# A change to a kernel

A Trainium2 kernel in raw Bass. Each change is traced through the code before it is run; then its result is given, and at the end why.

## The inputs

From the reference program:

~~~python
D_MODEL = 1024
BATCH = 1
SEQ = 512
DEPTH = 2
N_MIXERS = 2
N_MLA_LAYERS = (DEPTH + 1) // 2
N_DIFF_LAYERS = DEPTH // 2
MLA_NOPE = 128
MLA_ROPE = 64
MLA_V = 128
MLA_HEADS = D_MODEL // MLA_V
MLA_Q_LORA = 384
MLA_KV_LORA = 256
MLA_ROPE_THETA = 10000.0
DIFF_HEAD_DIM = 64
DIFF_HEADS = D_MODEL // (2 * DIFF_HEAD_DIM)
DIFF_ROT_DIM = DIFF_HEAD_DIM // 4
ROPE_THETA = 500000.0
D_FF = 4 * D_MODEL
Q_BLOCK = 128
DEEPNORM_ALPHA = (2 * DEPTH) ** 0.25
DEEPNORM_BETA = (8 * DEPTH) ** -0.25
LN_EPS = 1e-5
RMS_EPS = 1e-6
CHUNK = 64
FOX_HEADS = 8
FOX_HEAD_DIM = D_MODEL // FOX_HEADS
RET_HEADS = 4
RET_QK_DIM = D_MODEL // RET_HEADS
RET_V_DIM = 2 * D_MODEL // RET_HEADS
D_FF_2 = -(-8 * D_MODEL // (3 * 256)) * 256
ROPE_BASE = 10000.0
EPS = 1e-6
N_FOX_LAYERS = (DEPTH + 1) // 2
N_RET_LAYERS = DEPTH // 2
_drawn_inputs = setup_inputs
def setup_inputs(seed=0):
    out = dict(first_inputs(seed))
    for name, value in second_inputs(seed + 1).items():
        if name != "x":
            out[name + "_2"] = value
    return out
def setup_inputs(seed=0):
    import zlib
    import numpy as np
    out = dict(_drawn_inputs(seed))
    spreads = {}
    factors = {'mla_q_norm': 8.0,
     'mla_kv_norm': 8.0,
     'diff_lambda_q2': 8.0,
     'diff_subln': 5.651,
     'final_norm_2': 23.687,
     'norm_ffn_2': 2.692,
     'norm_mix_2': 2.89}
    for name, (base, spread) in spreads.items():
        noise = np.random.default_rng([zlib.crc32(name.encode()), seed]).standard_normal(out[name].shape)
        drawn = base * np.exp(spread * noise) if base else spread * noise
        out[name] = __import__('jax').numpy.asarray(drawn.astype(out[name].dtype))
    for name, factor in factors.items():
        out[name] = (out[name] * factor).astype(out[name].dtype)
    return out
~~~

## The kernel

This version passes the check below. Parts that the changes do not touch are left out, as marked.

~~~python
import math
from contextlib import ExitStack
import concourse.bass as bass
import numpy as np
from concourse import mybir
F32 = mybir.dt.float32
F32R = mybir.dt.float32r
I32 = mybir.dt.int32
ACT = mybir.ActivationFunctionType
ALU = mybir.AluOpType
AX = mybir.AxisListType.X
P = 128
T = 512
TT = T // P
D = 1024
KC = D // P
PAIRS = 4
NOPE, ROPE, MV = 128, 64, 128
QL, KVL = 384, 256
FF = 4096
G1 = FF // 256
# ... lines 22 to 27 left out
MLA_SCALE = (NOPE + ROPE) ** -0.5
DIFF_SCALE = 64 ** -0.5
FOX_SCALE = 128 ** -0.5
RET_SCALE = RDK ** -0.5
SLOT = 3 * 384 + 2 * 512
QUARTERS = 4
# ... lines 34 to 48 left out
def score_tiles(t):
    tiles = []
    for bank, places in DIFF_SCORES if t == "diff" else PLAIN_SCORES:
        end = len(tiles) + len(places)
# ... lines 53 to 67 left out
TAIL_BANK = {(which, n): 4 + n if which == 0 and n < 4 else n % 4 for which, n in TAIL}
TAIL_COUNT = {x: n + 1 for n, x in enumerate(TAIL)}
TAIL_FREE = {x: max([TAIL_COUNT[y] for y in TAIL[:at] if TAIL_BANK[y] == TAIL_BANK[x]], default=0) for at, x in enumerate(TAIL)}
TAIL_ADDS = ((0, 2, 1), (3,), (4, 5), (6, 7))
ROW_ADDS = ((0, 1), (2, 3), (4, 5), (6, 7))
def tiles_complete(groups):
    return [KC * (groups - 2) + TAIL_COUNT[1, 2 * tile + 1] for tile in range(TT)]
def rows_complete(groups):
    return [KC * (groups - 1) + 2 * tile + 2 for tile in range(TT)]
def halves_complete(groups):
    return [KC * (groups - 1) + TT + tile + 1 for tile in range(TT)]
RET_TAIL = [(0, 0), (0, 1), (0, 2), (1, 0), (1, 1), (0, 3), (1, 2), (1, 3)]
RET_COMPLETE = [RET_TAIL.index((1, tile)) + 1 for tile in range(TT)]
# ... lines 81 to 86 stand in the diff
    return 3 if head == HEADS - 1 else 7
def query_bank(t, p, j):
    if t == "mla":
        return (5, 4)[j] if p == 0 else 5
    return (0, 1)[j] if p == 0 else (5, 6)[j]
def key_bank(t, p, j):
    if t == "fox" and p == 0:
# ... lines 94 to 111 left out
def plan():
    units, blocks = [], []
    def unit(name, dmas=1):
        units.append((name, dmas))
    def done(name, *parts):
        blocks.extend((name, x) for x in parts)
# ... lines 118 to 125 left out
    def last_two(names):
        for which, n in TAIL:
            done(names[which], n)
    def relu_mlp(t):
        for g in range(G1 + 1):
            if g < G1:
                unit(f"{t}.u{g}"), done(f"{t}.u{g}", 0, 1)
            if g:
                unit(f"{t}.d{g - 1}")
            if 0 < g < G1 - 1:
# ... lines 136 to 148 stand in the diff
                unit(f"{t}.g{g}"), done(f"{t}.g{g}", 0, 1)
                unit(f"{t}.u{g}"), done(f"{t}.u{g}", 0, 1)
            if g:
                unit(f"{t}.d{g - 1}")
            if 0 < g < G2 - 1:
                done(f"{t}.d{g - 1}", *range(KC))
# ... lines 155 to 177 left out
NU = len(UNITS)
# ... lines 179 to 214 left out
def after(names, by=1):
# ... lines 216 to 219 left out
def memory(nc, ctx, dram):
    def sb(name, shape, dt=F32):
        return ctx.enter_context(nc.sbuf_tensor(name, shape, dt))
# ... lines 223 to 229 left out
    def upto(name, n):
        return sem(name), n + COUNTED.get(name, (name, 0))[1]
    m.sem, m.upto = sem, upto
    m.bank = [ctx.enter_context(nc.psum_tensor(f"bank{n}", [P, 512], F32)) for n in range(8)]
    m.w_raw, m.w_hi, m.w_lo = sb("w_raw", [P, 2, SLOT]), sb("w_hi", [P, 2, SLOT], F32R), sb("w_lo", [P, 2, SLOT], F32R)
    m.x = sb("x_residual", [P, TT, D])
    m.h_hi, m.h_lo = sb("h_hi", [P, KC, T], F32R), sb("h_lo", [P, KC, T], F32R)
    m.act_hi, m.act_lo = sb("act_hi", [P, 7, T], F32R), sb("act_lo", [P, 7, T], F32R)
    tok = sb("tokbuf", [P, KC * T])
    m.sq = tok[:, :].rearrange("p (k t) -> p k t", k=KC)
    m.normed = tok[:, 0:2 * D].rearrange("p (t d) -> p t d", t=2)
# ... lines 241 to 246 left out
    def view(at, n, a=None):
# ... lines 248 to 252 left out
    m.probs, m.probs2, m.turned = view(4096, 1280), view(5376, 1280), view(6656, 1280)
# ... lines 254 to 269 left out
    m.cols = sb("cols", [P, NROWS])
# ... lines 271 to 284 left out
    at = ROWS[name][0] + n
    return m.cols[:, at:at + 1]
def weight(m, names, width, kc):
    s = slot(names)
    return tuple(w[:, s, 0:width].rearrange("p (k n) -> p k n", k=kc) for w in (m.w_hi, m.w_lo))
def sp_program(m, sp):
    d, s = m.dram, m.sem
    def raw(names, at, width, kc=None):
# ... lines 293 to 299 left out
    def cols(w, first, n):
# ... lines 301 to 315 left out
    for name, (at, n) in ROWS.items():
# ... lines 317 to 421 left out
        at = (lambda first, width: along(i, [first + width * h for h in hs]) if i is not None else first + width * hs[0])
# ... lines 423 to 451 left out
def pool_program(m, pool):
# ... lines 453 to 464 left out
    rest = NU - first_plain - 1
# ... lines 466 to 470 left out
def pe_weights(m, pe, names, i=None, parts=QUARTERS):
    pe.wait_ge(*m.upto("w_lo_ready", along(i, [QUARTERS * INDEX[n] + parts for n in names])))
def pe_features(m, out, w, c0, x, kc):
    mm = m.nc.tensor.matmul
    for k in range(kc):
        hi, lo = w[0][:, k, c0:c0 + P], w[1][:, k, c0:c0 + P]
        mm(out, hi, x[0][:, k, :], start=k == 0, stop=False)
        mm(out, hi, x[1][:, k, :], start=False, stop=False)
        last = mm(out, lo, x[0][:, k, :], start=False, stop=k == kc - 1)
    last.then_inc(m.sem("blocks_done"), 1)
def pe_tokens(m, out, w, x, kc, t, n=256, c0=0):
    mm = m.nc.tensor.matmul
    for k in range(kc):
        hi, lo = x[0][:, k, t * P:(t + 1) * P], x[1][:, k, t * P:(t + 1) * P]
        mm(out, hi, w[0][:, k, c0:c0 + n], start=k == 0, stop=False)
        mm(out, hi, w[1][:, k, c0:c0 + n], start=False, stop=False)
        last = mm(out, lo, w[0][:, k, c0:c0 + n], start=False, stop=k == kc - 1)
    return last
def pe_first_blocks(m, pe, t, blocks):
    mm = m.nc.tensor.matmul
# ... lines 491 to 500 left out
                last.then_inc(m.sem("blocks_done"), 1)
# ... lines 502 to 512 left out
def pe_input_blocks(m, pe, t, unit, half, banks):
    s, b, mm = m.sem, m.bank, m.nc.tensor.matmul
    w, cols = weight(m, [unit], 2048, KC), slice(256 * half, 256 * half + 256)
    for j in range(2):
        for k in range(KC):
# ... lines 518 to 521 left out
            out, hi, lo = b[banks[j]][:, cols], w[0][:, k, j * P:(j + 1) * P], w[1][:, k, j * P:(j + 1) * P]
# ... lines 523 to 527 left out
def pe_input(m, pe, t, made, source, added, count, unit, turned=False, beside=None):
    for half in range(2):
        if half or not turned:
            pe_input_turn(m, pe, t, made, source, half)
        pe.wait_ge(*m.upto(added, count - 2))
        pe_input_blocks(m, pe, t, unit, half, (0, 1))
        if beside and not half:
            beside()
def pe_last_groups(m, pe, t, groups, beside, beside_at):
    s, mm = m.sem, m.nc.tensor.matmul
    names = [f"{t}.d{groups - 2}", f"{t}.d{groups - 1}"]
    base = KC * (groups - 2)
    for which, n in TAIL:
        at, w = 2 * ((groups - 2 + which) % 2), weight(m, [names[which]], 2048, 2)
        x, out, cols = (m.act_hi[:, at:at + 2, :], m.act_lo[:, at:at + 2, :]), m.bank[TAIL_BANK[which, n]][:, :], slice(512 * (n % 2), 512 * (n % 2) + 512)
# ... lines 543 to 571 left out
        last = m.nc.tensor.matmul(out[:, t:t + 1], squares[:, t * P:(t + 1) * P], m.ones[:, 0:1], start=True, stop=True)
# ... lines 573 to 575 left out
        last = m.nc.tensor.matmul(out[:, t * P:(t + 1) * P], m.ones[:, :], m.diag[:, t, :], start=True, stop=True)
# ... lines 577 to 604 left out
def pe_turn(m, pe, t, head):
    s, b, nc = m.sem, m.bank, m.nc
    pe.wait_ge(*m.upto(f"{t}_probs", TT * head + TT))
    for kbs in ((0,), (1, 3), (2,)):
        for kb in kbs:
            bank, at = TURN_AT[kb]
            for q in range(kb, TT):
                src = m.probs[:, PACKED[q] + kb * P:PACKED[q] + kb * P + P]
                last = nc.tensor.transpose(b[bank][:, at + (q - kb) * P:at + (q - kb) * P + P], src, m.ident)
        last.then_inc(s(f"{t}_turned"), 1)
def pe_values(m, pe, t, head, out):
    s, mm = m.sem, m.nc.tensor.matmul
# ... lines 617 to 628 left out
        last = mm(out[:, kb * P:T], m.v[:, kb, j * P:(j + 1) * P], m.turned[:, TURNED[kb]:TURNED[kb] + w],
                  start=n == 0, stop=n == 3, skip_group_check=True)
    last.then_inc(s(f"{t}_values"), 1)
def pe_scores(m, pe, t, head):
    s, b, mm = m.sem, m.bank, m.nc.tensor.matmul
# ... lines 634 to 647 left out
        places = {(q, n): (bank, at) for q, n, bank, at, _ in score_tiles("diff")}
# ... lines 649 to 667 left out
def pe_output(m, pe, t, p, ns, heads=(0, 1)):
    s, b, mm = m.sem, m.bank, m.nc.tensor.matmul
    w = weight(m, [f"{t}.o{p}"], 2048, 2)
    banks, at = output_banks(t, p), output_slot(p)
    for n in ns:
        out, cols = b[banks[n % len(banks)]][:, :], slice(512 * (n % 2), 512 * (n % 2) + 512)
        for j in heads:
            hi, lo = (a[:, at + j, n // 2 * P:n // 2 * P + P] for a in (m.act_hi, m.act_lo))
            if j == 0 and n >= len(banks):
                pe.wait_ge(*m.upto(f"{t}_acc", KC * p + n - len(banks) + 1))
            mm(out, hi, w[0][:, j, cols], start=j == 0, stop=False)
            mm(out, hi, w[1][:, j, cols], start=False, stop=False)
# ... lines 680 to 686 stand in the diff
    def wait(event, n):
        pe.wait_ge(*m.upto(f"{t}_{event}", n))
    def output_added(p, bank):
        banks = output_banks(t, p)
        wait("acc", KC * p + max(n for n in range(KC) if banks[n % len(banks)] == bank) + 1)
    def unit(x, p):
        return [f"mla.p{p}" if t == "mla" else f"{t}.{x}{p}"]
    def parts(x, p):
        sl = slot(unit(x, p))
        at, n, k = (0, 1152, 3) if x == "q" else (1152, 1024, 2)
        return tuple(w[:, sl, at:at + n].rearrange("p (k n) -> p k n", k=k) for w in (m.w_hi, m.w_lo))
    def queries(p, j):
        if j == 0:
            pe_weights(m, pe, unit("q", p))
        if p and j == 0:
            wait("v_in", TT * p), wait("k_in", 2 * p)
            if p > 1:
                output_added(p - 2, 5), output_added(p - 2, 6)
        elif p and t == "mla":
            wait("q_in", 2 * p + 1)
# ... lines 707 to 711 left out
    def keys(p, j):
        out = b[key_bank(t, p, j)][:, :]
        if t == "mla":
            if p and j:
                wait("k_in", 2 * p + 1)
            pe_features(m, out, parts("k", p), j * (NOPE + MV), kv_lat, 2)
            return
        if j == 0:
            pe_weights(m, pe, unit("k", p))
        if p:
            wait("q_in", 2 * p + j + 1)
        pe_features(m, out, weight(m, unit("k", p), 2048, KC), j * P, h, KC)
# ... lines 724 to 729 left out
    def values(p, tile):
        out = b[value_bank(t, p, tile // 2)][:, 256 * (tile % 2):256 * (tile % 2) + 256]
        if t == "mla":
            if p and tile == 0:
                wait("k_in", 2 * p + 2)
            elif p and tile == 2:
                wait("pe_scaled", p + 1)
            w = tuple(a.rearrange("p k (j n) -> p k j n", j=2)[:, :, :, NOPE:NOPE + MV] for a in parts("k", p))
            for k in range(2):
                hi, lo = (a[:, k, tile * P:(tile + 1) * P] for a in kv_lat)
# ... lines 740 to 742 left out
            last.then_inc(s("blocks_done"), 1)
# ... lines 744 to 746 left out
        if tile == 0 and p:
            wait("k_in", 2 * p + 1)
        elif tile == 2:
            wait("k_in", 2 * p + 2 if p else 1)
        pe_tokens(m, out, weight(m, unit("v", p), 2048, KC), h, KC, tile).then_inc(s("blocks_done"), 1)
    def head_values(head):
        p = head // 2
        wait("v_in", TT * p + TT)
        if head == 0 and t == "mla":
            wait("k_in", 2)
        elif 0 < head < HEADS - 1:
            wait("o_lo", head)
        if head % 2 == 0 and p in (1, 2):
            output_added(p - 1, 7)
        pe_values(m, pe, t, head, b[values_bank(head)])
    def turn_out(head):
        if t == "diff":
            pe.wait_ge(*m.upto("diff_o_normed", head + 1))
            for q in range(TT):
                last = m.nc.tensor.transpose(b[values_bank(head)][:, q * P:(q + 1) * P], m.tmp[:, 0, q * P:(q + 1) * P], m.ident)
            last.then_inc(s("diff_o_turned"), 1)
    def output(p, ns):
        if 0 in ns:
            pe_weights(m, pe, [f"{t}.o{p}"])
# ... lines 771 to 776 stand in the diff
            queries(0, 0), keys(0, 0), queries(0, 1), keys(0, 1), rotated_queries(0)
            for tile in range(TT):
                values(0, tile)
        else:
            gates = pe_fox_gates(m, pe) if t == "fox" else [lambda: None] * 3
            before_q()
            gates[0]()
            if t == "fox":
# ... lines 785 to 793 left out
    def project_and_attend(p):
# ... lines 795 to 821 left out
    def attend_last():
# ... lines 823 to 833 left out
        wait("o_lo", 2 * p + 1), wait("acc", KC * p)
        pe_output(m, pe, t, p, (0, 1), (0,))
        head_values(c)
        pe_output(m, pe, t, p, (2, 3), (0,))
        wait("turned_in", 3 * c + 3)
        turn_out(c)
        pe_output(m, pe, t, p, (4, 5, 6), (0,))
        wait("o_lo", 2 * p + 2)
# ... lines 842 to 850 stand in the diff
        pe.wait_ge(*m.upto("fox_wf_lo", 1))
        for t in range(TT):
            last = pe_tokens(m, b[4][:, 8 * t:8 * t + 8], (m.wf_hi, m.wf_lo), (m.h_hi, m.h_lo), KC, t, 8)
        last.then_inc(s("fox_logits"), 1)
# ... lines 855 to 868 left out
def pe_relu_mlp(m, pe, t, beside, beside_at=7):
# ... lines 870 to 879 left out
        at = 2 * (gs[0] % 2)
# ... lines 881 to 887 left out
                .then_inc(m.sem("blocks_done"), 1)
# ... lines 889 to 898 left out
def pe_swiglu(m, pe, t, beside, beside_at=7):
# ... lines 900 to 910 left out
        at = 2 * (gs[0] % 2)
# ... lines 912 to 918 left out
                .then_inc(m.sem("blocks_done"), 1)
# ... lines 920 to 936 left out
def pe_retention(m, pe, beside):
    s, b, mm, nc = m.sem, m.bank, m.nc.tensor.matmul, m.nc
    h = (m.h_hi, m.h_lo)
    def step(i, hs, project, attend, write=True):
# ... lines 941 to 955 left out
        def tokens(x, part):
# ... lines 957 to 959 left out
            for t in range(TT):
# ... lines 961 to 966 left out
                for k in range(4):
                    hi, lo = (a[:, 4 * part + k, t * P:(t + 1) * P] for a in h)
# ... lines 969 to 983 left out
        def values():
            left_before("decayed", TT, TT)
            left_before("v_in", TT, TT)
            for q in range(TT):
                if q == 3 and project and hs[0] > 1:
                    pe.wait_ge(*m.upto("ret_acc", along(i, [KC * (n - 2) + 6 for n in hs])))
                for kb in range(q + 1):
                    at = TURNED[kb] + (q - kb) * P
                    last = mm(b[2 + q][:, :], m.ra[:, at:at + P], m.rv[:, kb, :], start=kb == 0, stop=kb == q)
                last.then_inc(s("ret_values"), 1)
        def turn():
            left_before("gated", TT, TT)
            for c in range(4):
                for q in range(TT):
                    last = nc.tensor.transpose(b[2 + c][:, q * P:(q + 1) * P], m.ry[:, q, c * P:(c + 1) * P], m.ident)
                last.then_inc(s("ret_turned"), 1)
# ... lines 1000 to 1011 left out
        def held(half, tiles):
            h = RH - 2
            name = f"ret.o{half}{h}"
            if 0 in tiles:
                pe_weights(m, pe, [name])
            for n in tiles:
                if half:
                    pe.wait_ge(*m.upto("ret_acc", KC * h + n + 1))
                else:
                    pe.wait_ge(*m.upto("ret_g_in", TT * (RH - 1) + n + 1))
                pe_tokens(m, b[RET_BANKS[n]][:, :], weight(m, [name], 2048, 4), (m.act_hi[:, 0:4, :], m.act_lo[:, 0:4, :]), 4, n, 512)\
                    .then_inc(s("blocks_done"), 1)
        def last_output():
            h = RH - 1
            for n, (half, tile) in enumerate(RET_TAIL):
# ... lines 1027 to 1032 left out
                for k in range(4):
                    if n == 0:
                        pe.wait_ge(*m.upto("ret_o_lo", 4 * h + k + 1))
                    hi, lo = (a[:, RET_SLOTS[k], tile * P:(tile + 1) * P] for a in (m.act_hi, m.act_lo))
# ... lines 1037 to 1070 left out
def pe_program(m, pe):
    residual, normed = residual_tile(m), normed_tile(m)
    def turn(t, made, source):
        return lambda: pe_input_turn(m, pe, t, made, source, 0)
    def first_keys():
        pe.wait_ge(*m.upto("ffn1_acc", KC * G1))
        pe_input_blocks(m, pe, "fox", "fox.k0", 0, (2, 3))
    pe_start(m, pe)
# ... lines 1079 to 1089 stand in the diff
    pe_input(m, pe, "sw1", "sw1_normed", normed, "ret_acc", KC * RH, "sw1.g0", True)
    pe_swiglu(m, pe, "sw1", lambda: None)
def act_split(m, act, names, i=None):
    n0, sl = INDEX[names[0]], slot(names)
    width = SLOT if names[0].startswith("mla.p") else 2048
    act.wait_ge(*m.upto(f"w_landed{sl}", along(i, [LANDED[INDEX[n]] for n in names])))
    if n0 >= 2:
        act.wait_ge(*m.upto("blocks_done", along(i, [UNIT_DONE[UNITS[INDEX[n] - 2][0]] for n in names])))
    m.nc.scalar.activation(m.w_hi[:, sl, 0:width], m.w_raw[:, sl, 0:width], ACT.Copy).then_inc(m.sem("w_hi_ready"), 1)
def act_rope(m, act, t, steps):
# ... lines 1100 to 1103 left out
    run(m.rope_sin[:, :], m.ang, ACT.Sin, scale=m.rope_cols[:, c + 1:c + 2]).then_inc(s(f"{t}_rope_made"), 1)
    run(m.turns, m.ang, ACT.Abs).then_inc(s(f"{t}_rope_abs"), 1)
    act.wait_ge(*m.upto(f"{t}_rope_abs", 1))
    run(m.rope_cos[:, :], m.turns, ACT.Sin, scale=-1.0, bias=m.eps[:, 2:3]).then_inc(s(f"{t}_rope_made"), 1)
def act_start(m, act):
    s, b, run = m.sem, m.bank, m.nc.scalar.activation
    act_split(m, act, ["kv"])
    for k in range(KC):
        act.wait_ge(*m.upto("x_turned", k + 1))
        run(m.h_hi[:, k, :], b[k][:, :], ACT.Copy).then_inc(s("mla_h_hi"), 1)
    act_split(m, act, ["pe"])
    act.wait_ge(*m.upto("cols_turned", 1))
    run(m.cols[:, :], b[7][:, 0:NROWS], ACT.Copy).then_inc(s("cols_in"), 1)
    act_rope(m, act, "mla", ROPE_STEPS)
    act_split(m, act, ["cq"])
    def latent(n, bank, name, part, gain, at):
        act.wait_ge(*m.upto("blocks_done", BLOCK[name, part]))
        if n == 0:
            act.wait_ge(*m.upto("cols_in", 1))
        run(m.act_hi[:, n, :], bank[:, :], ACT.Copy, scale=col(m, gain, at)).then_inc(s("lat_hi"), 1)
# ... lines 1124 to 1134 left out
    for n, (bank, rows) in enumerate(((b[0], m.rb[:, :]), (b[1], m.rb_q))):
# ... lines 1136 to 1147 left out
def act_layernorm(m, act, t, to, first, second):
# ... lines 1149 to 1151 left out
    def scale(tile):
        if to == "fox":
            act.wait_ge(*m.upto(f"{t}_done", tile + 1))
            act_std(m, act, "fox", tile, 1)
# ... lines 1156 to 1168 left out
def act_rms(m, act, t, added, complete, first, second):
    def scale(tile):
        act.wait_ge(*m.upto(added, complete[tile]))
        act_std(m, act, t, tile, 1)
    scale(0), scale(1)
    if first:
        act_split(m, act, [first])
    scale(2)
    act_high(m, act, t, 0)
    scale(3)
    act_split(m, act, [second])
    act_high(m, act, t, 1)
def act_pairs(m, act, t):
    s, b, run = m.sem, m.bank, m.nc.scalar.activation
    def exps(head):
        maps = 2 if t == "diff" else 1
        for nth, (q, n, *_) in enumerate(score_tiles(t)):
            w, row = (q + 1) * P, slice(maps * q + n, maps * q + n + 1)
            out = (m.probs, m.probs2)[n][:, PACKED[q]:PACKED[q] + w]
            act.wait_ge(*m.upto(f"{t}_neg_max", TT * maps * head + nth + 1))
            run(out, out, ACT.Exp, scale=-1.0, bias=m.neg_max[:, row], accum_out=m.row_sum[:, row]).then_inc(s(f"{t}_exps"), 1)
    def turned(head):
        for n, w in enumerate((512, 512, 256)):
            act.wait_ge(*m.upto(f"{t}_turned", 3 * head + n + 1))
            run(m.turned[:, 512 * n:512 * n + w], b[n][:, 0:w], ACT.Copy).then_inc(s(f"{t}_turned_in"), 1)
    def head_out(head):
# ... lines 1195 to 1208 left out
    def head_hi(head):
        if t == "diff":
            act.wait_ge(*m.upto("diff_o_turned", head + 1))
            run(m.act_hi[:, output_slot(head // 2) + head % 2, :], b[values_bank(head)][:, :], ACT.Copy, scale=m.lam[:, 6:7])\
                .then_inc(s("diff_o_hi"), 1)
    def values(p, half):
        names = [f"mla.p{p}" if t == "mla" else f"{t}.v{p}"]
        for tile in (2 * half, 2 * half + 1):
            part = tile | 1
            act.wait_ge(*m.upto("blocks_done", BLOCK[names[0], f"v{part}" if t == "mla" else part]))
            src = b[value_bank(t, p, half)][:, 256 * (tile % 2):256 * (tile % 2) + 256]
            scale = m.rcol[:, tile:tile + 1] if t == "mla" else 1.0
            run(m.v[:, tile, :], src, ACT.Copy, scale=scale).then_inc(s(f"{t}_v_in"), 1)
    def split(name):
        act_split(m, act, [name])
# ... lines 1224 to 1238 left out
    def project_and_attend(p):
# ... lines 1240 to 1263 left out
        exps(c + 1)
    def attend_last():
        a, c = HEADS - 2, HEADS - 1
        turned(a)
        head_out(a)
        exps(c)
        head_hi(a)
        split(after([f"{t}.o{PAIRS - 1}"])[0])
# ... lines 1272 to 1281 stand in the diff
    e = m.gate_f[:, 1, :, :]
    act.wait_ge(*m.upto("fox_z", TT))
    run(e, m.gate_f[:, 0, :, :], ACT.Abs).then_inc(s("fox_gate_steps"), 1)
    act.wait_ge(*m.upto("fox_gate_steps", 1))
    run(e, e, ACT.Exp, scale=-1.0).then_inc(s("fox_gate_steps"), 1)
# ... lines 1287 to 1289 left out
def act_fox_sums(m, act):
# ... lines 1291 to 1293 left out
    run(m.c_rows[0:8, :], m.bank[0][0:8, :], ACT.Copy, scale=-1.0).then_inc(s("fox_c_high"), 1)
    act.wait_ge(*m.upto("sel_in", 16))
    run(m.sel_r[0:64, :, :], m.sel[0:64, :, :], ACT.Copy).then_inc(s("fox_sel"), 1)
def act_relu_mlp(m, act, t):
    s, b, run = m.sem, m.bank, m.nc.scalar.activation
    def up(gs, i=None):
# ... lines 1300 to 1302 left out
        for j in range(2):
            if j and gs[0] == G1 - 1:
                act_split(m, act, [f"{t}.d{G1 - 1}"])
            act.wait_ge(*m.upto("blocks_done", block_done(i, names, j)))
# ... lines 1307 to 1310 left out
            run(m.act_hi[:, 2 * (gs[0] % 2) + j, :], m.relu[:, j, :], ACT.Square).then_inc(s(f"{t}_a_hi"), 1)
# ... lines 1312 to 1351 left out
def act_retention(m, act):
    s, b, run = m.sem, m.bank, m.nc.scalar.activation
    def step(i, hs, project, attend, write=True):
        def left_before(sem, per, more):
            act.wait_ge(*m.upto(f"ret_{sem}", along(i, [per * (x - 1) + more for x in hs])))
        def split(names):
            act_split(m, act, names, i)
# ... lines 1359 to 1376 left out
        if project:
            for x in "vg":
# ... lines 1379 to 1384 left out
                for t in range(TT):
                    act.wait_ge(*m.upto("blocks_done", block_done(i, names, t)))
# ... lines 1387 to 1403 left out
def act_program(m, act):
# ... lines 1405 to 1407 left out
    act_layernorm(m, act, "ln0", "ffn0", None, "ffn0.u1")
    act_relu_mlp(m, act, "ffn0")
    act_layernorm(m, act, "ln1", "diff", "diff.q0", "diff.k0")
    run = m.nc.scalar.activation
# ... lines 1412 to 1424 stand in the diff
    act_rms(m, act, "sw1", "ret_acc", [KC * (RH - 1) + n for n in RET_COMPLETE], "sw1.g0", "sw1.u0")
    act_swiglu(m, act, "sw1")
    act_end(m, act)
ROPE_STEPS = 8
def dve_rope(m, dve, t, n_in):
    s, v = m.sem, m.nc.vector
    c = 2 * (t == "diff")
    step = [0]
    def done(ins):
        ins.then_inc(s(f"{t}_rope_steps"), 1)
        step[0] += 1
        if step[0] < ROPE_STEPS:
            dve.wait_ge(*m.upto(f"{t}_rope_steps", step[0]))
# ... lines 1438 to 1444 left out
        done(v.scalar_tensor_tensor(out=m.ang, in0=m.turns, scalar=-part, in1=m.ang, op0=ALU.mult, op1=ALU.add))
# ... lines 1446 to 1452 left out
def dve_rotate(m, dve, out, src, swapped, turned, sem_steps, before):
# ... lines 1454 to 1456 left out
    v.tensor_tensor(turned, src, m.rope_cos[:, :], ALU.mult).then_inc(s(sem_steps), 1)
    dve.wait_ge(*m.upto(sem_steps, before(4)))
# ... lines 1459 to 1490 left out
        at = TT * n
# ... lines 1492 to 1499 left out
    tile, half = (n % TT, n // TT) if t == "ret" else (n // 2, n % 2)
    return m.x[:, tile, 512 * half:512 * half + 512]
def dve_add_block(m, dve, t, n, bank, names, part, i, steps, first, sums=False, before=None):
    s, v = m.sem, m.nc.vector
    x = residual_block(m, t, n)
    dve.wait_ge(*m.upto("blocks_done", block_done(i, names, part)))
    if not first:
        dve.wait_ge(*m.upto(f"{t}_acc", before or along(i, [KC * (g - 1) + n + 1 for g in steps])))
    if sums:
        v.scalar_tensor_tensor(out=x, in0=x, scalar=1.0, in1=bank[:, :], op0=ALU.mult, op1=ALU.add,
                               accum_out=m.x_sum[:, n:n + 1]).then_inc(s(f"{t}_acc"), 1)
    elif first and t in POST_NORMED:
        v.scalar_tensor_tensor(out=x, in0=x, scalar=ALPHA, in1=bank[:, :], op0=ALU.mult, op1=ALU.add).then_inc(s(f"{t}_acc"), 1)
    else:
        v.tensor_tensor(x, x, bank[:, :], ALU.add).then_inc(s(f"{t}_acc"), 1)
def dve_low(m, dve, t, half):
    for j in range(4):
        dve.wait_ge(*m.upto(f"{t}_h_hi", 4 * half + j + 1))
        hi, lo = (h[:, 2 * j:2 * j + 2, 256 * half:256 * half + 256] for h in (m.h_hi, m.h_lo))
# ... lines 1519 to 1531 left out
def dve_layernorm(m, dve, add, added, complete, t, rows, to, held):
    s, v = m.sem, m.nc.vector
    def center(tile):
        add(tile)
        dve.wait_ge(*m.upto(added, complete[tile]))
        at = slice(2 * tile, 2 * tile + 1), slice(2 * tile + 1, 2 * tile + 2)
        mean = m.x_neg_mean[:, tile:tile + 1]
        v.tensor_scalar(mean, m.x_sum[:, at[0]], m.x_sum[:, at[1]], -1.0 / D, ALU.add, ALU.mult).then_inc(s(f"{t}_mean"), 1)
# ... lines 1540 to 1544 left out
    def finish(tile):
# ... lines 1546 to 1549 left out
        v.scalar_tensor_tensor(out=m.x[:, tile, :], in0=m.centered[:, tile % 2, :], scalar=m.x_rstd[:, tile:tile + 1], in1=m.shift,
                               op0=ALU.mult, op1=ALU.add).then_inc(s(f"{t}_done"), 1)
    def scale(tile):
        if to == "fox":
            dve_rms_tile(m, dve, "fox", tile, m.normed[:, tile % 2, :], 1)
    center(0), center(1), held(0), finish(0), held(1), finish(1), scale(0), scale(1), held(2), held(3), center(2)
    dve_low(m, dve, to, 0)
    center(3), finish(2), finish(3), scale(2), scale(3)
    dve_low(m, dve, to, 1)
# ... lines 1559 to 1565 stand in the diff
POST_NORMED = ("mla", "ffn0", "diff", "ffn1")
def by_tile(order, add):
    def whole(tile):
        for n in order[tile]:
            add(n)
    return whole
def dve_pairs(m, dve, t, end):
    s, b, v = m.sem, m.bank, m.nc.vector
    maps = 2 if t == "diff" else 1
    def maxima(head):
        for nth, (q, n, bank, at, _) in enumerate(score_tiles(t)):
            w, row = (q + 1) * P, slice(maps * q + n, maps * q + n + 1)
            if t == "diff":
                for a_map in range(2):
                    if DIFF_READY[bank][a_map]:
                        dve.wait_ge(*m.upto(f"diff_map{a_map}", TT * head + DIFF_READY[bank][a_map]))
            else:
                dve.wait_ge(*m.upto(f"{t}_scores", TT * head + q + 1))
            v.tensor_tensor_reduce((m.probs, m.probs2)[n][:, PACKED[q]:PACKED[q] + w], b[bank][:, at:at + w], m.mask[:, T - w:T], -1.0, -MASKED,
                                   ALU.add, ALU.min, m.neg_max[:, row]).then_inc(s(f"{t}_neg_max"), 1)
    def normalize(head, nths=range(TT)):
        for nth in nths:
            q, exps = query_tiles(t)[nth]
            dve.wait_ge(*m.upto(f"{t}_exps", TT * maps * head + exps))
# ... lines 1590 to 1605 left out
    def take(x, p, j):
        name = f"mla.p{p}" if t == "mla" else f"{t}.{x}{p}"
        dve.wait_ge(*m.upto("blocks_done", BLOCK[name, f"{x}{j}" if t == "mla" else j]))
        bank = b[(query_bank if x == "q" else key_bank)(t, p, j)]
# ... lines 1610 to 1617 left out
        if t == "diff":
            scale = DIFF_SCALE if x == "q" else 1.0
            swapped, turned = (m.rtmp[:, 2 * (x == "k") + e, :] for e in range(2))
# ... lines 1621 to 1627 left out
            v.scalar_tensor_tensor(out=swapped, in0=swapped, scalar=scale, in1=m.rope_sin[:, :], op0=ALU.mult, op1=ALU.mult).then_inc(s(steps), 1)
            dve.wait_ge(*m.upto(steps, 3 * n + 3))
            v.tensor_tensor(out[:, j, :], turned, swapped, ALU.add).then_inc(s(f"diff_{x}_in"), 1)
        elif t == "fox":
            v.tensor_scalar(out[:, j, :], bank[:, :], FOX_SCALE if x == "q" else 1.0, None, ALU.mult).then_inc(s(f"fox_{x}_in"), 1)
        else:
            rows = m.rb_q if x == "q" else m.rb[:, :]
            scale = 1.0 if x == "k" else MLA_SCALE
            v.scalar_tensor_tensor(out=out[:, j, :], in0=bank[:, :], scalar=scale, in1=rows, op0=ALU.mult, op1=ALU.mult)\
                .then_inc(s(f"{t}_{x}_in"), 1)
    def take_rotated(p):
        dve.wait_ge(*m.upto("blocks_done", BLOCK[f"mla.p{p}", "pe"]))
        if p:
            dve.wait_ge(*m.upto("mla_pe_in", p))
        v.scalar_tensor_tensor(out=m.tmp[:, 2, :], in0=b[rotated_bank(p)][:, :], scalar=MLA_SCALE, in1=m.rb_q, op0=ALU.mult, op1=ALU.mult)\
            .then_inc(s("mla_pe_scaled"), 1)
        dve.wait_ge(*m.upto("mla_pe_scaled", p + 1))
# ... lines 1645 to 1650 stand in the diff
            dve.wait_ge(*m.upto("diff_o_turned", head))
        v.tensor_tensor(m.tmp[:, 0, :].rearrange("p (q d) -> p q d", q=TT), b[values_bank(head)][:, :].rearrange("p (q d) -> p q d", q=TT),
                        m.o_rstd[:, :].unsqueeze(2).to_broadcast([P, TT, P]), ALU.mult).then_inc(s("diff_o_normed"), 1)
    def head_low(head):
        dve.wait_ge(*m.upto(f"{t}_o_hi", head + 1))
        at, out = output_slot(head // 2) + head % 2, b[values_bank(head)]
        if t == "diff":
            v.scalar_tensor_tensor(out=m.act_lo[:, at, :], in0=out[:, :], scalar=m.lam[:, 6:7], in1=m.act_hi[:, at, :].bitcast(F32),
                                   op0=ALU.mult, op1=ALU.subtract).then_inc(s("diff_o_lo"), 1)
        else:
            v.tensor_tensor(m.act_lo[:, at, :], out[:, :], m.act_hi[:, at, :].bitcast(F32), ALU.subtract).then_inc(s(f"{t}_o_lo"), 1)
# ... lines 1662 to 1673 left out
    def project_and_attend(p):
# ... lines 1675 to 1692 left out
    def attend_last():
        p = PAIRS - 1
        a, c = HEADS - 2, HEADS - 1
        added(p - 1, 3)
        if t == "diff":
            maxima(c), head_norm(a)
        else:
            head_low(a), maxima(c)
        for n in range(TT):
            added(p - 1, TT + n)
            normalize(c, [n])
        if t == "diff":
# ... lines 1705 to 1714 stand in the diff
    v.tensor_scalar(m.c_rows[0:64, :], m.mask[0:64, :], 0.0, None, ALU.mult).then_inc(s("fox_c_clear"), 1)
    take("q", 0, 0), take("q", 0, 1)
    dve.wait_ge(*m.upto("fox_logits", 1))
    for t in range(TT):
        v.tensor_tensor(m.gate_f[:, 0, t, :], b[4][:, 8 * t:8 * t + 8], m.b_f[:, :], ALU.add).then_inc(s("fox_z"), 1)
    z, e, log_f, ln, u, rec = (m.gate_f[:, n, :, :] for n in range(6))
    dve.wait_ge(*m.upto("fox_gate_steps", 2))
    v.tensor_scalar(u, e, 1.0, None, ALU.add).then_inc(s("fox_log1p"), 1)
    dve.wait_ge(*m.upto("fox_log1p", 1))
    v.scalar_tensor_tensor(out=e, in0=u, scalar=-1.0, in1=e, op0=ALU.add, op1=ALU.subtract).then_inc(s("fox_log1p"), 1)
# ... lines 1725 to 1730 left out
    v.tensor_tensor(log_f, log_f, e, ALU.add).then_inc(s("fox_log_f"), 1)
# ... lines 1732 to 1738 left out
def dve_lambda(m, dve):
    s, v = m.sem, m.nc.vector
    dve.wait_ge(*m.upto("lam_in", 64))
    for n in range(2):
# ... lines 1743 to 1745 left out
        v.tensor_reduce(m.lam[:, n:n + 1], m.lam_in[:, 2 * n, :], AX, ALU.add).then_inc(s("lam_dots"), 1)
# ... lines 1747 to 1752 left out
def dve_last_groups(m, dve, t, groups, sums):
    base = KC * (groups - 2)
    def adder(which):
        def add(n):
            before = base + TAIL_COUNT[0, n] if which else base - KC + n + 1
            dve_add_block(m, dve, t, n, m.bank[TAIL_BANK[which, n]], [f"{t}.d{groups - 2 + which}"], n, None, None, False, sums and which == 1, before)
# ... lines 1759 to 1792 left out
def dve_swiglu(m, dve, t, end):
    s, b, v = m.sem, m.bank, m.nc.vector
    def up(gs, i=None):
        at = 2 * (gs[0] % 2)
# ... lines 1797 to 1821 left out
def dve_retention(m, dve, end):
    s, b, v = m.sem, m.bank, m.nc.vector
    def step(i, hs, project, attend, write=True):
        def left_before(sem, per, more):
            dve.wait_ge(*m.upto(f"ret_{sem}", along(i, [per * (x - 1) + more for x in hs])))
        def take(x):
            out, scale = (m.q, 1.0) if x == "q" else (m.k, RET_SCALE)
            t = [m.rtmp[:, n, :] for n in range(4)]
            steps = s(f"ret_{x}_steps")
            def before(n):
# ... lines 1832 to 1855 left out
        def held(n):
            h = RH - 2
            dve_add_block(m, dve, "ret", n, b[RET_BANKS[n % 4]], [f"ret.o{n // 4}{h}"], n % 4, None, [h], False)
# ... lines 1859 to 1901 left out
        def add(n):
            half, tile = RET_TAIL[n]
            block = TT * half + tile
            dve_add_block(m, dve, "ret", block, b[RET_LAST_BANKS[n]], [f"ret.o{half}{RH - 1}"], tile, None, None, False, False, KC * (RH - 2) + block + 1)
        done = [0]
# ... lines 1907 to 1916 left out
def dve_end(m, dve, add, held):
    def scale(tile):
        dve_rms_tile(m, dve, "out", tile, m.x[:, tile, :], 5)
    add(0), add(1), scale(0), held(0), held(1), scale(1), held(2), held(3), add(2), scale(2), add(3), scale(3)
def dve_program(m, dve):
# ... lines 1922 to 1925 left out
    dve_relu_mlp(m, dve, "ffn0", "ln0", layernorm(1, "ffn0", "diff"))
    dve_lambda(m, dve)
    dve.wait_ge(*m.upto("diff_rope_made", 2))
    dve.wait_ge(*m.upto("ln1_done", TT))
    dve_pairs(m, dve, "diff", layernorm(2, "diff", "ffn1"))
    dve_relu_mlp(m, dve, "ffn1", "ln2", layernorm(3, "ffn1", "fox"))
# ... lines 1932 to 1938 stand in the diff
    with ExitStack() as ctx:
        m = memory(nc, ctx, dram)
        block = ctx.enter_context(nc.Block())
        @block.sync
        def _(sp):
            sp_program(m, sp)
        @block.gpsimd
# ... lines 1946 to 1957 left out
    at = np.arange(P)
# ... lines 1959 to 1962 left out
    mla = 10000.0 ** (-np.arange(0, ROPE, 2) / ROPE)
# ... lines 1964 to 1995 left out
~~~

## The check

Each version is built for the chip and then run in the instruction-level simulator with its race detector on. The run must end, and the outputs must be finite and agree with the reference within bounds. A version can fail by a data race, a semaphore race, a deadlock, NaN or inf, wrong values, a read of memory that it has not written, or a refusal by the build. The simulator fills memory that was never written with NaN and refuses most reads of bytes that still belong to an earlier tile.

## Change 1, to the kernel above

~~~diff
--- before.py
+++ after.py
@@ -81,6 +81,23 @@
 RET_BANKS = (0, 1, 6, 7)
 RET_SLOTS = (4, 5, 6, 0)
 RET_LAST_BANKS = (6, 7, 4, 5, 0, 1, 2, 3)
+DRAIN = {
+    "diff": [(0, n) for n in range(5)] + [(1, n) for n in range(4)] + [(0, n) for n in range(5, 8)] + [(1, n) for n in range(4, 8)],
+    "fox": [(0, n) for n in range(3)] + [(1, n) for n in range(4)] + [(0, n) for n in range(3, 8)] + [(1, n) for n in range(4, 8)],
+}
+DRAIN_BANK = {
+    "diff": {0: (5, 6, 5, 6, 4, 4, 7, 0), 1: (5, 6, 0, 1, 2, 1, 3, 2)},
+    "fox": {0: (4, 5, 6, 5, 6, 7, 0, 1), 1: (0, 1, 2, 4, 2, 3, 2, 3)},
+}
+DRAIN_COUNT = {t: {x: KC * (PAIRS - 2) + at + 1 for at, x in enumerate(DRAIN[t])} for t in DRAIN}
+DRAIN_BASE = KC * (PAIRS - 2)
+def drain_freed(t, which, n):
+    bank = DRAIN_BANK[t][which][n]
+    return max([DRAIN_COUNT[t][y] for y in DRAIN[t][:DRAIN[t].index((which, n))] if DRAIN_BANK[t][y[0]][y[1]] == bank], default=0)
+def drain_turned(t, before):
+    return max(DRAIN_COUNT[t][y] for y in DRAIN[t][:DRAIN[t].index(before)] if DRAIN_BANK[t][y[0]][y[1]] >= 4)
+def drain_complete(t):
+    return [DRAIN_COUNT[t][1, 2 * tile + 1] for tile in range(TT)]
 def output_slot(p):
     return 0 if p == PAIRS - 1 else 5
 def values_bank(head):
@@ -136,13 +153,21 @@
                 done(f"{t}.d{g - 1}", *range(KC))
         last_two([f"{t}.d{G1 - 2}", f"{t}.d{G1 - 1}"])
     def pairs(t):
-        for p in range(PAIRS + 1):
-            if p < PAIRS:
-                unit(f"{t}.q{p}"), unit(f"{t}.k{p}"), unit(f"{t}.v{p}")
+        last = PAIRS - 1
+        for p in range(PAIRS):
+            unit(f"{t}.q{p}"), unit(f"{t}.k{p}"), unit(f"{t}.v{p}")
+            if p < last:
                 done(f"{t}.q{p}", 0, 1), done(f"{t}.k{p}", 0, 1)
-                done(f"{t}.v{p}", *range(TT))
+            else:
+                done(f"{t}.q{p}", 0), done(f"{t}.k{p}", 0), done(f"{t}.q{p}", 1), done(f"{t}.k{p}", 1)
+            done(f"{t}.v{p}", *range(TT))
             if p:
-                unit(f"{t}.o{p - 1}"), done(f"{t}.o{p - 1}", *range(KC))
+                unit(f"{t}.o{p - 1}")
+            if 0 < p < last:
+                done(f"{t}.o{p - 1}", *range(KC))
+        unit(f"{t}.o{last}")
+        for which, n in DRAIN[t]:
+            done(f"{t}.o{last - 1 + which}", n)
     def swiglu(t):
         for g in range(G2 + 1):
             if g < G2:
@@ -680,7 +705,7 @@
             last = mm(out, lo, w[0][:, j, cols], start=False, stop=j == 1)
         if 1 in heads:
             last.then_inc(s("blocks_done"), 1)
-def pe_pairs(m, pe, t, before_q=None):
+def pe_pairs(m, pe, t, before_q=None, beside=None):
     s, b, mm = m.sem, m.bank, m.nc.tensor.matmul
     h = (m.h_hi, m.h_lo)
     q_lat, kv_lat = (m.act_hi[:, 2:5, :], m.act_lo[:, 2:5, :]), (m.act_hi[:, 0:2, :], m.act_lo[:, 0:2, :])
@@ -771,6 +796,92 @@
             wait("v_in", TT * min(p + 2, PAIRS))
             wait("o_lo", 2 * p + 2)
         pe_output(m, pe, t, p, ns)
+    def last_pair():
+        p = PAIRS - 1
+        a, c = 2 * p, 2 * p + 1
+        q1 = b[query_bank(t, p, 1)][:, :]
+        def second_queries(chunks):
+            w = weight(m, unit("q", p), 2048, KC)
+            for k in chunks:
+                hi, lo = w[0][:, k, P:2 * P], w[1][:, k, P:2 * P]
+                mm(q1, hi, m.h_hi[:, k, :], start=k == 0, stop=False)
+                mm(q1, hi, m.h_lo[:, k, :], start=False, stop=False)
+                last = mm(q1, lo, m.h_hi[:, k, :], start=False, stop=k == KC - 1)
+            if KC - 1 in chunks:
+                last.then_inc(s("blocks_done"), 1)
+        def block(which, n, heads=(0, 1)):
+            if which == 0 and n == 0:
+                pe_weights(m, pe, unit("o", p - 1))
+                wait("v_in", TT * p + 2)
+                wait("o_lo", 2 * p)
+            if which == 1 and n == 0 and 0 in heads:
+                pe_weights(m, pe, unit("o", p))
+                wait("o_lo", 2 * p + 1)
+            if which == 1 and 1 in heads:
+                wait("o_lo", 2 * p + 2)
+            freed = drain_freed(t, which, n)
+            if 0 in heads and freed:
+                wait("acc", freed)
+            w, at = weight(m, unit("o", p - 1 + which), 2048, 2), output_slot(p - 1 + which)
+            out, cols = b[DRAIN_BANK[t][which][n]][:, :], slice(512 * (n % 2), 512 * (n % 2) + 512)
+            for j in heads:
+                hi, lo = (x[:, at + j, n // 2 * P:n // 2 * P + P] for x in (m.act_hi, m.act_lo))
+                mm(out, hi, w[0][:, j, cols], start=j == 0, stop=False)
+                mm(out, hi, w[1][:, j, cols], start=False, stop=False)
+                last = mm(out, lo, w[0][:, j, cols], start=False, stop=j == 1)
+            if 1 in heads:
+                last.then_inc(s("blocks_done"), 1)
+        def turn_input(first_after):
+            wait("acc", drain_turned(t, first_after))
+            beside()
+        pe_turn(m, pe, t, a - 2)
+        queries(p, 0)
+        head_values(a - 2)
+        pe_scores(m, pe, t, a - 1)
+        keys(p, 0)
+        turn_out(a - 2)
+        second_queries(range(0, 4))
+        pe_turn(m, pe, t, a - 1)
+        second_queries(range(4, KC))
+        head_values(a - 1)
+        pe_scores(m, pe, t, a)
+        keys(p, 1)
+        turn_out(a - 1)
+        values(p, 0)
+        pe_turn(m, pe, t, a)
+        values(p, 1)
+        pe_scores(m, pe, t, c)
+        values(p, 2), values(p, 3)
+        block(0, 0)
+        head_values(a)
+        pe_turn(m, pe, t, c)
+        block(0, 1)
+        head_values(c)
+        block(0, 2)
+        if t == "diff":
+            block(0, 3)
+            turn_out(a)
+            block(0, 4)
+            turn_out(c)
+            for n in range(5):
+                block(1, n, (0,))
+            for n in range(4):
+                block(1, n, (1,))
+            block(0, 5), block(0, 6), block(0, 7)
+            block(1, 4, (1,))
+            block(1, 5), block(1, 6)
+            turn_input((1, 7))
+            block(1, 7)
+        else:
+            for n in range(4):
+                block(1, n, (0,))
+            for n in range(4):
+                block(1, n, (1,))
+            for n in range(3, KC):
+                block(0, n)
+            turn_input((1, 4))
+            for n in range(4, KC):
+                block(1, n)
     def project_first():
         if t == "mla":
             pe.wait_ge(*m.upto("lat_lo", 5))
@@ -842,9 +953,12 @@
         pe_output(m, pe, t, p, range(7), (1,))
         pe_output(m, pe, t, p, (7,))
     project_first()
-    for p in range(1, PAIRS):
-        project_and_attend(p)
-    attend_last()
+    project_and_attend(1), project_and_attend(2)
+    if t == "mla":
+        project_and_attend(3)
+        attend_last()
+    else:
+        last_pair()
 def pe_fox_gates(m, pe):
     s, b, mm, nc = m.sem, m.bank, m.nc.tensor.matmul, m.nc
     def logits():
@@ -1079,11 +1193,13 @@
     pe_pairs(m, pe, "mla")
     pe_input(m, pe, "ffn0", "ln0_done", residual, "mla_acc", KC * PAIRS, "ffn0.u0")
     pe_relu_mlp(m, pe, "ffn0", turn("diff", "ln1_done", residual))
-    pe_pairs(m, pe, "diff", lambda: pe_input(m, pe, "diff", "ln1_done", residual, "ffn0_acc", KC * G1, "diff.q0", True))
-    pe_input(m, pe, "ffn1", "ln2_done", residual, "diff_acc", KC * PAIRS, "ffn1.u0")
+    pe_pairs(m, pe, "diff", lambda: pe_input(m, pe, "diff", "ln1_done", residual, "ffn0_acc", KC * G1, "diff.q0", True),
+             turn("ffn1", "ln2_done", residual))
+    pe_input(m, pe, "ffn1", "ln2_done", residual, "diff_acc", KC * PAIRS, "ffn1.u0", True)
     pe_relu_mlp(m, pe, "ffn1", turn("fox", "fox_normed", normed))
-    pe_pairs(m, pe, "fox", lambda: pe_input(m, pe, "fox", "fox_normed", normed, "ffn1_acc", KC * G1, "fox.q0", True, first_keys))
-    pe_input(m, pe, "sw0", "sw0_normed", normed, "fox_acc", KC * PAIRS, "sw0.g0")
+    pe_pairs(m, pe, "fox", lambda: pe_input(m, pe, "fox", "fox_normed", normed, "ffn1_acc", KC * G1, "fox.q0", True, first_keys),
+             turn("sw0", "sw0_normed", normed))
+    pe_input(m, pe, "sw0", "sw0_normed", normed, "fox_acc", KC * PAIRS, "sw0.g0", True)
     pe_swiglu(m, pe, "sw0", turn("ret", "ret_normed", normed))
     pe_input(m, pe, "ret", "ret_normed", normed, "sw0_acc", KC * G2, "ret.q0", True)
     pe_retention(m, pe, lambda: pe_input_turn(m, pe, "sw1", "sw1_normed", normed, 0))
@@ -1272,10 +1388,35 @@
         turned(c)
         head_out(c)
         head_hi(c)
+    def last_pair():
+        p = PAIRS - 1
+        a, c = 2 * p, 2 * p + 1
+        turned(a - 2)
+        split(f"{t}.k{p}")
+        head_out(a - 2)
+        exps(a - 1)
+        head_hi(a - 2)
+        turned(a - 1)
+        split(f"{t}.v{p}")
+        head_out(a - 1)
+        exps(a)
+        split(f"{t}.o{p - 1}")
+        head_hi(a - 1)
+        turned(a)
+        values(p, 0)
+        exps(c)
+        values(p, 1)
+        split(f"{t}.o{p}")
+        turned(c)
+        head_out(a), head_out(c)
+        head_hi(a), head_hi(c)
     project_first()
-    for p in range(1, PAIRS):
-        project_and_attend(p)
-    attend_last()
+    project_and_attend(1), project_and_attend(2)
+    if t == "mla":
+        project_and_attend(3)
+        attend_last()
+    else:
+        last_pair()
 def act_fox_gates(m, act, split_v, split_q):
     s, b, run = m.sem, m.bank, m.nc.scalar.activation
     split_v()
@@ -1412,13 +1553,13 @@
     act.wait_ge(*m.upto("lam_dots", 2))
     run(m.lam[:, 2:4], m.lam[:, 0:2], ACT.Exp).then_inc(s("lam_exp"), 1)
     act_pairs(m, act, "diff")
-    act_layernorm(m, act, "ln2", "ffn1", None, "ffn1.u1")
+    act_layernorm(m, act, "ln2", "ffn1", "ffn1.u0", "ffn1.u1")
     act_relu_mlp(m, act, "ffn1")
     act.wait_ge(*m.upto("wf_in", 32))
     run(m.wf_hi[:, :, :], m.wf[:, :, :], ACT.Copy).then_inc(s("fox_wf_hi"), 1)
     act_layernorm(m, act, "ln3", "fox", "fox.q0", "fox.k0")
     act_pairs(m, act, "fox")
-    act_rms(m, act, "sw0", "fox_acc", rows_complete(PAIRS), None, "sw0.u0")
+    act_rms(m, act, "sw0", "fox_acc", drain_complete("fox"), "sw0.g0", "sw0.u0")
     act_swiglu(m, act, "sw0")
     act_rms(m, act, "ret", "sw0_acc", tiles_complete(G2), "ret.q0", "ret.k0")
     act_retention(m, act)
@@ -1559,7 +1700,7 @@
 def dve_rms(m, dve, add, t, rows, held):
     def scale(tile):
         dve_rms_tile(m, dve, t, tile, m.normed[:, tile % 2, :], rows)
-    add(0), add(1), scale(0), held(0), held(1), scale(1), held(2), held(3), add(2)
+    add(0), add(1), scale(0), held(0), held(1), scale(1), held(2), held(3), held(4), add(2)
     dve_low(m, dve, t, 0)
     add(3), scale(2), scale(3)
     dve_low(m, dve, t, 1)
@@ -1645,6 +1786,8 @@
         dve_rotate(m, dve, m.q_pe, m.tmp[:, 2, :], m.tmp[:, 0, :], m.tmp[:, 1, :], "mla_pe_steps", lambda n: 6 * p + n).then_inc(s("mla_pe_in"), 1)
     def head_norm(head):
         dve.wait_ge(*m.upto("diff_o_std", TT * head + TT))
+        if head:
+            dve.wait_ge(*m.upto("diff_o_normed", head))
         v.reciprocal(m.o_rstd[:, :], m.o_std[:, :]).then_inc(s("diff_o_rstd"), 1)
         dve.wait_ge(*m.upto("diff_o_rstd", head + 1))
         if head:
@@ -1705,10 +1848,34 @@
             head_low(a), head_norm(c)
         head_low(c)
         end(by_tile(ROW_ADDS, lambda n: added(p, n, t in POST_NORMED)), rows_complete(PAIRS), lambda n: None)
+    def last_pair():
+        p = PAIRS - 1
+        a, c = 2 * p, 2 * p + 1
+        def drained(which, n):
+            before = DRAIN_COUNT[t][0, n] if which else KC * (p - 2) + n + 1
+            dve_add_block(m, dve, t, n, b[DRAIN_BANK[t][which][n]], [f"{t}.o{p - 1 + which}"], n, None, None, False,
+                          which == 1 and t in POST_NORMED, before)
+        take("q", p, 0)
+        if t == "diff":
+            maxima(a - 1), head_norm(a - 2), normalize(a - 1), take("k", p, 0), head_low(a - 2), take("q", p, 1)
+            maxima(a), head_norm(a - 1), normalize(a), take("k", p, 1), head_low(a - 1), maxima(c)
+        else:
+            head_low(a - 2), maxima(a - 1), normalize(a - 1), take("k", p, 0), take("q", p, 1)
+            head_low(a - 1), maxima(a), normalize(a), take("k", p, 1), maxima(c)
+        normalize(c, [0]), drained(0, 0), normalize(c, [1, 2, 3])
+        if t == "diff":
+            head_norm(a), drained(0, 1), head_norm(c), drained(0, 2), head_low(a), drained(0, 3), head_low(c), drained(0, 4)
+        else:
+            head_low(a), drained(0, 1), head_low(c), drained(0, 2)
+        rest = [n for which, n in DRAIN[t] if which == 0][5 if t == "diff" else 3:]
+        end(by_tile(ROW_ADDS, lambda n: drained(1, n)), drain_complete(t), lambda n: drained(0, rest[n]) if n < len(rest) else None)
     project_first()
-    for p in range(1, PAIRS):
-        project_and_attend(p)
-    attend_last()
+    project_and_attend(1), project_and_attend(2)
+    if t == "mla":
+        project_and_attend(3)
+        attend_last()
+    else:
+        last_pair()
 ROT_SWAP = list(range(8, 16)) + list(range(8)) + list(range(16, 32))
 def dve_fox_gates(m, dve, take):
     s, b, v = m.sem, m.bank, m.nc.vector
@@ -1932,7 +2099,7 @@
     dve.wait_ge(*m.upto("fox_wf_hi", 1))
     m.nc.vector.tensor_tensor(m.wf_lo[:, :, :], m.wf[:, :, :], m.wf_hi[:, :, :].bitcast(F32), ALU.subtract).then_inc(m.sem("fox_wf_lo"), 1)
     dve_pairs(m, dve, "fox", lambda add, _, held: dve_rms(m, dve, add, "sw0", 2, held))
-    dve_swiglu(m, dve, "sw0", lambda add, held: dve_rms(m, dve, add, "ret", 3, held))
+    dve_swiglu(m, dve, "sw0", lambda add, held: dve_rms(m, dve, add, "ret", 3, lambda n: held(n) if n < 4 else None))
     dve_retention(m, dve, lambda add: dve_rms(m, dve, add, "sw1", 4, lambda n: None))
     dve_swiglu(m, dve, "sw1", lambda add, held: dve_end(m, dve, add, held))
 def two_blocks(nc, dram):
~~~

### Trace

1. Hunks in order.
 - New tables `DRAIN`, `DRAIN_BANK`, `DRAIN_COUNT`, `drain_freed`, `drain_turned`, `drain_complete`: order, banks and `acc` counts of the last two outputs.
 - `plan().pairs`: pair 3 completes as q0,k0,q1,k1,v0..v3, then the sixteen `DRAIN` blocks.
 - `pe_pairs`: argument `beside` and `last_pair`; banks 0-7, `acc`, `o_lo`, `v_in`, `blocks_done`.
 - `pe_program`: the half-0 turns of ffn1 and sw0 move into the pairs.
 - `act_pairs.last_pair`; `act_layernorm`/`act_rms` now split ffn1.u0 and sw0.g0.
 - `dve_rms` calls `held(4)`; `head_norm` waits on `diff_o_normed`; DVE `last_pair`; the other `held` user is guarded by `n < 4`.

2. Does DVE add in the order that `DRAIN_COUNT` assumes? The base is 8*(4-2)=16. Diff list: (0,0..4) give 17..21, (1,0..3) give 22..25, (0,5..7) give 26..28, (1,4..7) give 29..32. DVE diff does `drained(0,0)` to `drained(0,4)`, then `dve_layernorm`: center(0) adds (1,0),(1,1); center(1) adds (1,2),(1,3); held 0,1,2 add (0,5),(0,6),(0,7); held(3) has nothing; center(2) adds (1,4),(1,5); center(3) adds (1,6),(1,7). It matches. Fox: (0,0..2) 17..19, (1,0..3) 20..23, held 0..4 add (0,3..7) 24..28, then (1,4..7) 29..32. It matches, and `held(4)` is what makes the fifth fit. Retention passes `lambda n: None`, and ret is guarded.

3. Does PE issue in plan order? Completing increments in diff: (0,0),(0,1),(0,2),(0,3),(0,4); heads (0,) add nothing; then (1,0..3), (0,5),(0,6),(0,7), (1,4) by its head 1, (1,5),(1,6),(1,7). Same as the list. Fox: (0,0..2),(1,0..3),(0,3..7),(1,4..7), the same. Pair 3: queries(3,0), keys(3,0), `second_queries` closing at chunk 7, keys(3,1), values 0..3, as planned.

4. Are drain banks free? Diff: (0,2) on 5 waits 17; (0,3) on 6 waits 18; (1,0) on 5 waits 19; (1,1) on 6 waits 20; (0,5) on 4 waits 21; (0,7) on 0 waits 24, for (1,2); (1,5) on 1 waits 25; (1,7) on 2 waits 29. (1,2),(1,3),(1,4) start in banks 0,1,2, last holding head 7's turned tiles, which `head_values(c)` consumed through ACT's copies. (1,6) on bank 3 and (0,6) on bank 7 follow `wait("o_lo", 2 * p + 2)`, so both heads' banks are read out. (1,4)'s open group in bank 2 is untouched by (0,5..7) in 4,7,0; a start clears `has_written` bits only in its own bank, so its sum survives. Fox: (0,3) on 5 waits 18, (0,4) on 6 waits 19, (1,3) on 4 waits 17, (0,6) on 0 waits 20, (0,7) on 1 waits 21, (1,4) on 2 waits 22, (1,6) on 2 waits 29, (1,7) on 3 waits 30. Closed.

5. The first drain blocks: bank 5 (diff) or 4 (fox) after `wait("v_in", TT * p + 2)`, bank 6 or 5 after `head_values(a)`, which waits for v_in 16. The value banks are left out; the waits fit a first and second half.

6. Can the diff tail deadlock? DVE: normalize(7), head_norm(6), drained(0,1), head_norm(7), drained(0,2), head_low(6), drained(0,3), head_low(7), drained(0,4). head_norm(7) needs `diff_o_turned` 7, from `turn_out(a)` after block(0,3), which needs acc 18, already given. `turn_out(c)` needs `diff_o_normed` 8, given by head_norm(7). Block (1,0) needs acc 19 and o_lo 7, both issued by DVE without needing (1,x). ACT's head_hi(a) follows head_out(c), whose values PE issued earlier. No cycle.

7. Turns at the end. Diff: `drain_turned` before (1,7) is the count of (0,6), 27; fox before (1,4) is (0,5) on 7, 26. The turn needs tiles 0 and 1 only, given after (1,3). In fox, DVE normalizes tile 1 after held(1), both before (1,4). ACT's scale(2) waits acc 30, reached after PE resumes; PE's turn does not wait on ACT's later copies as far as printed. Half 0 of `pe_input` then uses banks 0,1 at acc 30; the adds still open are in banks 2,3. Closed.

8. Weight slots. ACT splits k3 (after o1), v3 (after q3), o2 (after k3), o3 (after v3), then ffn1.u0 or sw0.g0 (after o2's last block (0,7)). (0,7) waits only on acc 24 or 21, so the split before high(0) is met. The second split waits for (1,7), issued without it. No gap.

9. Operands of pair 3. take("q",3,1) overwrites `m.q[:, 1]` after maxima(5) has seen the scores of head 5. ACT's v copies wait for v3 blocks, issued after head_values(5). maxima(7) rewrites `m.probs` only after scores(7), behind pe_turn(6) on PE. Closed.

10. `pe_scores(c)` now precedes `head_values(a)`. Banks 0-2 hold head 6's turned tiles until ACT copies them. Does scores(7) wait for `turned_in`? Lines 634 to 647 are left out; undecided.

11. ACT now runs `head_out(a), head_out(c)` back to back. Previously `head_hi(a)`, waiting on `diff_o_turned`, stood between and put DVE's read of `m.o_std` before the next write. Now PE's head_values(7) waits for neither `o_lo` nor `diff_o_rstd` (`0 < head < HEADS - 1` excludes it), so only a wait inside head_out can order the rewrite of `o_std`. Lines 1195 to 1208 are left out. The mirror hazard, `o_rstd` overwritten by `reciprocal` while the product reads it, is closed by the added `diff_o_normed` wait; `m.tmp[:, 0]` is closed by `diff_o_turned`. Undecided for `o_std`.

12. o1's additions: `last_pair` adds nothing of output 1, while PE waits on `output_added(1, ...)` and DVE on 9+n. Whether iteration 2 finishes them lies in lines 1675 to 1692, left out. The plan completes all of o1 before q3, which is consistent with it.

13. Every printed count, bank and order agrees. The riskiest new access is the reuse of drain banks and of `o_rstd`, closed by `wait("acc", freed)` and by `dve.wait_ge(*m.upto("diff_o_normed", head))`. The remaining risk is a race on `o_std` or banks 0-2, resting on unseen lines. The forecast is a pass, with a data race as the alternative.

Verdict before the run: it passes the check (chance of passing: 69 in 100).

### Result

The version deadlocked.

~~~text
DeadlockException: Deadlock detected!
simulate(): machine quiescent with 14 timeline(s) still parked — deadlock:
  Core 0: DVE waits for an instruction of its own.
  The program has branches, so an instruction said to be still to come may never run.
  Core 0: DVE is stuck at I-14295 (TensorTensor, kernel.py:1655): softmax_acc (Sem168) is 86 and must be >= 88. DVE I-14295 (TensorTensor, kernel.py:1655) would add 1, but DVE is stuck at it; 9 more instructions would add to it.
  Core 0: SP is stuck at I-315 (DMACopy, kernel.py:351)
~~~

## Trying a fix

The message has DVE at a plain add of `dve_add_block`, with `softmax_acc` at 86 and 88 required. Nine further adds plus the stuck one make ten, so the end is 96. That fits fox on a likely offset of 64: fox stands at 22 and needs 24. `DRAIN["fox"]` puts (1,0..3) at 20 to 23 and (0,3) at 24. DVE, at (1,3), takes `before = DRAIN_COUNT[t][0, n]`, which is 24, the count of a later add of its own. Step 2 compared orders, not this argument. A repair has to make each add wait for the previous add to its block: 12 for (1,3), 23 for (0,3). The same slip is in `drain_complete`: tile 1 is declared complete at 23, before (0,3) adds to it. The order itself is sound, so both counts are derived from it.

~~~diff
--- before.py
+++ after.py
@@ -98,5 +98,5 @@
     return max(DRAIN_COUNT[t][y] for y in DRAIN[t][:DRAIN[t].index(before)] if DRAIN_BANK[t][y[0]][y[1]] >= 4)
 def drain_complete(t):
-    return [DRAIN_COUNT[t][1, 2 * tile + 1] for tile in range(TT)]
+    return [max(DRAIN_COUNT[t][which, 2 * tile + half] for which in range(2) for half in range(2)) for tile in range(TT)]
 def output_slot(p):
     return 0 if p == PAIRS - 1 else 5
@@ -1853,5 +1853,6 @@
         a, c = 2 * p, 2 * p + 1
         def drained(which, n):
-            before = DRAIN_COUNT[t][0, n] if which else KC * (p - 2) + n + 1
+            earlier = DRAIN[t][:DRAIN[t].index((which, n))]
+            before = max([DRAIN_COUNT[t][y] for y in earlier if y[1] == n], default=KC * (p - 2) + n + 1)
             dve_add_block(m, dve, t, n, b[DRAIN_BANK[t][which][n]], [f"{t}.o{p - 1 + which}"], n, None, None, False,
                           which == 1 and t in POST_NORMED, before)
~~~

Every add now waits for a count already given by an earlier add, so (1,3) proceeds at 22 and (0,3) follows at 24. ACT's `scale(1)` waits for 24, which `held(0)` gives before DVE's own `scale(1)`, so no new cycle appears. Diff counts stay the same. Block 3 is summed in another order, a rounding difference only. The risk is a later race in the fox tail or in the sw0 turns, whose lines are partly left out; a pass is more likely. Chance of passing: 82 in 100.

The patched version passed the check.

The run confirms the two edits together; `drain_complete` was not tested alone, and the patched version was not run on a chip. The patch cures the fault: the drain order, banks and early turns stay, and no wait that a chip would need is dropped. Tile 1 of fox now counts as complete at 24, its last add, where 23 was too early. Moving (0,3) ahead of (1,3) in the fox table, PE and DVE is another possible place to mend. The `softmax_acc` offset rests on left-out lines.

## Why change 1 failed

The rule comes from the code: an in-order stream cannot wait for its own later increment. Before the change all of output 2 was added before output 3, so the previous add to a block always came earlier and a tile's last output-3 add completed it. The Trainium skill's hang page lists unsatisfiable semaphore waits as a cause, and its VectorE queue is strict FIFO, so a chip would hang too (not run).

The trace in hindsight. Step 2 stopped short: the order that it found is true, but it did not show that the adds can run. It compared sequence with sequence and never evaluated `before` for each `drained(1, n)`. For n = 0..3 of fox that gives 17, 18, 19, 24 against own positions 20, 21, 22, 23; the last exceeds its position. Its remark on `held(4)` is true of the number of adds, but says nothing about the waits.

Step 6 tested only the diff tail for deadlock. Step 7's "given after (1,3)" is false for fox: (1,3) never runs, and even past it tile 1 would lack (0,3) until `held(0)`. Its claim that ACT's `scale(2)` reaches 30 fails for fox too, and so does step 8's "No gap": PE issues (0,7), so the count that the first split waits for is given, but ACT stops before that split, in `scale(1)` at `acc` 23, and PE stops in `turn_input` at `acc` 26 and never issues (1,7). Step 13's "Every printed count ... agrees" repeats the error. Step 4's freed counts recount correctly.

The `o_std` and bank 0-2 suspicions of steps 10 and 11 concern code that the patch leaves alone; the patched version passed the race detector, which settles nothing about a chip.

To carry over. When two partial outputs are added to the same residual block and their order is rearranged, compute for each in-order add the count it waits for and check that it is lower than the add's own position, separately for each table (`diff`, `fox`). Take a tile's completion count from the last add to it, whichever output that add belongs to.
